# A change to a kernel

A Trainium2 kernel in raw Bass. Each change is traced through the code before it is run; then its result is given, and at the end why.

## The inputs

From the reference program:

~~~python
D_MODEL = 1024
BATCH = 1
SEQ = 2048
DEPTH = 1
DEC_BATCH = 8
DEC_SEQ = 8
PAST_LEN = 2048
PAGE_SIZE = 128
HEAD_DIM = 64
A_HEADS = 6
A_WIDTH = A_HEADS * HEAD_DIM
DILATED = ((128, 1), (512, 4), (2048, 16))
MAX_WINDOW = 2048
BAND_BLOCK = 128
LRU_BLOCKS = 6
LRU_BLOCK_DIM = 64
LRU_WIDTH = LRU_BLOCKS * LRU_BLOCK_DIM
CONV_W = 4
LRU_C = 8.0
C_HEADS = 6
C_KDIM = 128
C_VDIM = 64
C_KWIDTH = C_HEADS * C_KDIM
C_VWIDTH = C_HEADS * C_VDIM
C_CHUNK = 64
MIX_WIDTH = A_WIDTH + LRU_WIDTH + C_VWIDTH
SPLIT_SIZES = (A_WIDTH, A_WIDTH, A_WIDTH, A_WIDTH, LRU_WIDTH, LRU_WIDTH, C_KWIDTH, C_KWIDTH, C_VWIDTH, C_VWIDTH)
IN_WIDTH = sum(SPLIT_SIZES)
RMS_EPS = 1e-6
kernel_name = 'hybrid_dilated_rglru_hgrn2_step'
_drawn_inputs = setup_inputs
def setup_inputs(seed: int = 0) -> dict:
    key = jax.random.key(seed)
    ks = jax.random.split(key, 20)
    f32 = jnp.float32
    w_buf = min(MAX_WINDOW, PAST_LEN)
    nrm = lambda k, shape: jax.random.normal(k, shape, dtype=f32)
    return {
        'x_prompt': nrm(ks[0], (BATCH, SEQ, D_MODEL)),
        'x_sample': nrm(ks[1], (DEC_BATCH, DEC_SEQ, D_MODEL)),
        'cache_k_win': nrm(ks[2], (DEPTH, DEC_BATCH, w_buf, A_HEADS, HEAD_DIM)),
        'cache_v_win': nrm(ks[3], (DEPTH, DEC_BATCH, w_buf, A_HEADS, HEAD_DIM)),
        'state_conv': 0.5 * nrm(ks[4], (DEPTH, DEC_BATCH, CONV_W - 1, LRU_WIDTH)),
        'state_lru': 0.5 * nrm(ks[5], (DEPTH, DEC_BATCH, LRU_WIDTH)),
        'state_hgrn': 0.3 * nrm(ks[6], (DEPTH, DEC_BATCH, C_HEADS, C_KDIM, C_VDIM)),
        'norm_g': 1.0 + 0.02 * nrm(ks[7], (DEPTH, D_MODEL)),
        'w_in': nrm(ks[8], (DEPTH, D_MODEL, IN_WIDTH)) * D_MODEL ** -0.5,
        'conv_w': nrm(ks[9], (DEPTH, CONV_W, LRU_WIDTH)) * CONV_W ** -0.5,
        'conv_b': 0.01 * nrm(ks[10], (DEPTH, LRU_WIDTH)),
        'lru_w_a': nrm(ks[11], (DEPTH, LRU_BLOCKS, LRU_BLOCK_DIM, LRU_BLOCK_DIM)) * LRU_BLOCK_DIM ** -0.5,
        'lru_b_a': 0.01 * nrm(ks[12], (DEPTH, LRU_WIDTH)),
        'lru_w_x': nrm(ks[13], (DEPTH, LRU_BLOCKS, LRU_BLOCK_DIM, LRU_BLOCK_DIM)) * LRU_BLOCK_DIM ** -0.5,
        'lru_b_x': 0.01 * nrm(ks[14], (DEPTH, LRU_WIDTH)),
        'lru_lambda': jax.random.uniform(ks[15], (DEPTH, LRU_WIDTH), dtype=f32, minval=4.3, maxval=9.0),
        'hgrn_lb_logits': 0.1 * nrm(ks[16], (DEPTH, C_KWIDTH)),
        'hgrn_norm_g': 1.0 + 0.02 * nrm(ks[17], (DEPTH, C_VWIDTH)),
        'w_out': nrm(ks[18], (DEPTH, MIX_WIDTH, D_MODEL)) * MIX_WIDTH ** -0.5,
        'final_norm_g': 1.0 + 0.02 * nrm(ks[19], (D_MODEL,)),
    }
def setup_inputs(seed=0):
    import zlib
    import numpy as np
    out = dict(_drawn_inputs(seed))
    spreads = {}
    factors = {'state_hgrn': 4.867,
     'lru_b_a': 21.791,
     'lru_b_x': 23.594,
     'hgrn_norm_g': 25.771,
     'final_norm_g': 8.0,
     'cache_k_win': 6.073,
     'cache_v_win': 4.733}
    for name, (base, spread) in spreads.items():
        noise = np.random.default_rng([zlib.crc32(name.encode()), seed]).standard_normal(out[name].shape)
        drawn = base * np.exp(spread * noise) if base else spread * noise
        out[name] = jnp.asarray(drawn.astype(out[name].dtype))
    for name, factor in factors.items():
        out[name] = (out[name] * factor).astype(out[name].dtype)
    return out
~~~

## The kernel

This version passes the check below. Parts that the changes do not touch are left out, as marked.

~~~python
from contextlib import ExitStack, contextmanager
import itertools
import numpy as np
import concourse.bass as bass
from concourse import mybir
F32 = mybir.dt.float32
F32R = mybir.dt.float32r
I32 = mybir.dt.int32
ALU = mybir.AluOpType
ACT = mybir.ActivationFunctionType
AX_X = mybir.AxisListType.X
P = 128
D = 1024
KD = D // P
SEQ = 2048
NB, NT = 8, 8
NS = NB * NT
T = SEQ + NS
NTILE = SEQ // P
EPS = 1e-6
HD = 64
NH = 6
# ... lines 23 to 25 left out
NF = 21
# ... lines 27 to 30 left out
BASE = 0
DILATED = ((128, 1), (512, 4), (2048, 16))
SCALE = HD ** -0.5
NC = DILATED[1][1]
# ... lines 35 to 41 left out
    def __init__(self, eng, sem, base=0):
        self.eng, self.sem, self.n, self.base = eng, sem, 0, base
# ... lines 44 to 49 left out
def constants(nc, sem, con):
    made = sem("c_made")
    with nc.Block() as block:
        @block.gpsimd
        def _(pool):
# ... lines 55 to 103 left out
def front_schedule():
    order = [("v", 0, 0)]
    add = lambda *steps: order.extend(steps)
    split = lambda ci: add(("wh", ci, 0), ("wl", ci, 0))
    blocks = lambda k0, k1: add(*((s, 0, k) for s in ("th", "tl") for k in range(k0, k1)))
# ... lines 109 to 223 left out
def front(nc, sem, io, con, zf, zt, zs, mab, mt):
# ... lines 225 to 231 left out
    with ExitStack() as ctx:
# ... lines 233 to 281 left out
        bank = [ctx.enter_context(nc.psum_tensor(f"f_bank{b}", [P, 512], F32)) for b in range(3)]
# ... lines 283 to 301 left out
        S = {n: sem("f_" + n) for n in names}
# ... lines 303 to 345 left out
        blocks = lambda t, n, hs: t[:, 0:n].rearrange("p (c w) -> p c w", w=2 * hs)
# ... lines 347 to 353 left out
        def _(sp):
# ... lines 355 to 401 left out
            def load_v(v):
                h, g, t0, n, nt, _ = unit(v)
# ... lines 404 to 411 left out
            def load_gate(v):
                h, g, t0, n, nt, _ = unit(v)
# ... lines 414 to 432 left out
            for s in sched:
# ... lines 434 to 508 left out
                elif kind == "hg":
                    h, g, t0, n, nt, _ = unit(a)
# ... lines 511 to 525 left out
        def _(pool):
# ... lines 527 to 551 left out
            def level(v, l):
                h, g, t0, n, nt, _ = unit(v)
# ... lines 554 to 565 left out
            for kind, a, b in sched:
# ... lines 567 to 589 left out
                elif kind == "hd":
                    h, g, t0, n, nt, _ = unit(a)
# ... lines 592 to 603 left out
        def _(act):
            A = nc.scalar.activation
            def square(i):
                n = TTILES[i][1]
                act.wait_ge(x_in[i % NX], BASE + 16 * (i // NX + 1))
                if i >= NN:
                    act.wait_ge(S["turned"], BASE + 2 * (i - NN + 1))
                A(xn[i % NN][:n, :], xt[i % NX][:n, :], ACT.Square, accum_out=st[i % NN][:n, 0:1]).then_inc(S["squares"], 1)
            def high(i):
                t0, n = TTILES[i]
                for q in range(2):
                    act.wait_ge(S["turned"], BASE + 2 * i + q + 1)
                    src = tps[2 * (i % 2) + q][:].rearrange("p (k t) -> p k t", t=P)
                    A(normed(con, 0, slice(4 * q, 4 * q + 4), t0, n), src[:, :, :n], ACT.Copy).then_inc(S["h_hi"], 1)
# ... lines 618 to 624 left out
            def split_high(ci):
                act.wait_ge(S["w_scaled"], BASE + ci + 1)
                released(ci)
                A(hi(ci), raw(ci), ACT.Copy).then_inc(S["w_high"], 1)
            def split_high_t(tg, k):
# ... lines 630 to 635 left out
                A(blk(w_hi, k), t_raw(tg, k), ACT.Copy, scale=gk[:, k:k + 1]).then_inc(S["t_high"], 1)
            def out(s):
# ... lines 638 to 642 left out
                if kind == "t":
                    n = TTILES[s[2]][1]
                    r, used = stages[s]
                    if used:
                        act.wait_ge(z_store[r], BASE + 16 * used)
# ... lines 648 to 653 left out
                    else:
                        A(stage[r][:n, 0:AW], src[:n, 0:AW], ACT.Copy).then_inc(S["z_out"], 1)
# ... lines 656 to 659 left out
                if kind in "qa":
                    r, used = stages[s]
                    if used:
                        act.wait_ge(z_store[r], BASE + 16 * used)
                    if kind == "q":
                        act.wait_ge(S["k_low"], BASE + NFG * 3)
                        ins = A(by_class(s_high[:, :m]), in_turn(src[:, :m]), ACT.Copy)
                        if m < n:
                            ins = A(stage[r][:, m:n], src[:, m:n], ACT.Copy)
                        ins.then_inc(S["z_out"], 1)
# ... lines 670 to 672 left out
                elif kind == "k":
# ... lines 674 to 687 left out
                    A(by_class(s_high[:, :m]), in_turn(src[:, :m]), ACT.Copy).then_inc(S["z_out"], 1)
                elif kind == "g":
                    if c:
                        act.wait_ge(S["mixed"], BASE + NFG * (c - 1) + s[2] + 1)
                    A(gb[:, t0:t0 + n], src[:, :n], ACT.Copy).then_inc(S["z_out"], 1)
                else:
                    if c:
                        act.wait_ge(S["conv"], BASE + NFG * (c - 1) + min(s[2] + 2, NFG))
                    if t0 + n <= SEQ:
                        A(xpad[:, 3 + t0:3 + t0 + n], src[:, :n], ACT.Copy).then_inc(S["z_out"], 1)
                    else:
                        A(xpad[:, 3 + t0:XPAD], src[:, 0:TAIL], ACT.Copy)
                        A(smp[:, :, 3:11], seg(src), ACT.Copy).then_inc(S["z_out"], 1)
            def gates(u):
# ... lines 702 to 714 left out
                A(sq[:, :n], rg[:, :n], ACT.Tanh, scale=par[:, 7, c:c + 1]).then_inc(S["root"], 1)
                act.wait_ge(S["root"], BASE + 2 * u + 1)
                A(rg[:, :n], rg[:, :n], ACT.Exp, scale=par[:, 6, c:c + 1]).then_inc(S["decay"], 1)
# ... lines 718 to 730 left out
            def hgrn_gates(v):
                h, g, t0, n, nt, _ = unit(v)
# ... lines 733 to 742 left out
                A(key[:, :n], f[:, :n], ACT.Sigmoid, scale=-1.0).then_inc(S["f_out"], 1)
                A(kd[:, :n], c[:, :n], ACT.Sigmoid).then_inc(S["c_sig"], 1)
                nc.scalar.preload_act_table_set(LOG_EXP)
            def hgrn_logs(v):
                h, n, x = v // NFG, unit(v)[3], cum[v % 2]
                act.wait_ge(S["f_sig"], BASE + v + 1)
                A(x[:, :n], x[:, :n], ACT.Ln, bias=lbl[:, 3, h:h + 1], scale=lbl[:, 1, h:h + 1]).then_inc(S["log_g"], 1)
                act.wait_ge(S["f_out"], BASE + v + 1)
                A(rel[v % 2][:, :n], key[:, :n], ACT.Ln, bias=tiny[:, 0:1], scale=lbl[:, 1, h:h + 1]).then_inc(S["log_k"], 1)
            for s in sched:
# ... lines 753 to 769 left out
                elif kind == "s":
                    act.wait_ge(S["s_turned"], BASE + 1)
                    A(orow, tps[2][:OROWS, 0:AW], ACT.Copy).then_inc(S["s_copied"], 1)
# ... lines 773 to 778 left out
                elif kind == "hc1":
                    h, n = a // NFG, unit(a)[3]
                    act.wait_ge(S["log_k"], BASE + a + 1)
                    A(key[:, :n], key[:, :n], ACT.Copy, scale=lbl[:, 1, h:h + 1]).then_inc(S["gated"], 1)
                elif kind == "h1":
# ... lines 784 to 787 left out
                    A(gone[:, :n], key[:, :n], ACT.Identity, bias=con["one"][:, 0:1], scale=-1.0).then_inc(S["g_one"], 1)
# ... lines 789 to 803 left out
                elif kind == "hk":
# ... lines 805 to 808 left out
                    A(kdt[:, :n], kp[:, :n], ACT.Copy).then_inc(S["kd_copied"], 1)
# ... lines 810 to 816 left out
        def _(dve):
# ... lines 818 to 833 left out
            def scale(ci):
# ... lines 835 to 877 left out
            def convolve(u):
# ... lines 879 to 891 left out
                for j in range(4):
                    for m, (dst, src) in enumerate(parts):
                        if j == 0:
                            ins = V.tensor_scalar(dst, src(0), cw[:, c, 0:1], vec[:, c, 0:1], ALU.mult, ALU.add)
                        else:
                            ins = V.scalar_tensor_tensor(out=dst, in0=src(j), scalar=cw[:, c, j:j + 1], in1=dst,
# ... lines 898 to 905 left out
                else:
                    ins.then_inc(S["conv"], 1)
            def recur(u):
# ... lines 909 to 926 left out
                if g == NFG - 1:
                    own.mark(V.tensor_copy(hpo[:, c, :], h[:, TAIL - 1:TAIL]))
                    ins = V.tensor_copy(hso[:, c, :], seg(h)[:, :, NT - 1])
                    if c == NC3 - 1:
                        ins.then_inc(S["states"], 1)
# ... lines 932 to 940 left out
            def silu(s):
                i, n = place[s], FG[s[2]][1]
                z = stage[stages[s][0]][:, :n]
                dve.wait_ge(S["ga_sig"], BASE + gated.index(s) + 1)
# ... lines 945 to 965 left out
            def scan(v):
# ... lines 967 to 970 left out
                for j in range(nt):
                    b = x[:, j * P:(j + 1) * P]
                    ins = V.tensor_tensor_scan(b, con["one"][:, :], b, 0.0, ALU.mult, ALU.add)
                ins.then_inc(S["b_ready"], 1)
# ... lines 975 to 1021 left out
            def statistics(v):
# ... lines 1023 to 1026 left out
                if v:
                    dve.wait_ge(S["scaled"], BASE + v)
                V.tensor_scalar(mean[:, 1, 0:nt], mean[:, 0, 0:nt], 1.0 / HD, EPS, ALU.mult, ALU.add).then_inc(S["stat"], 1)
            def output(v):
                nt = unit(v)[4]
                o, w = v3(oc)[:, 0:nt, :], v3(sg)[:, 0:nt, :]
                dve.wait_ge(S["scaled"], BASE + v + 1)
# ... lines 1034 to 1108 left out
        def _(pe):
            def turn(i):
# ... lines 1111 to 1114 left out
                for q in range(2):
# ... lines 1116 to 1118 left out
                    mm.then_inc(S["turned"], 1)
            def bank_free(i):
# ... lines 1121 to 1126 left out
                elif kind == "a":
                    pe.wait_ge(S["ga_out"], BASE + gated.index(s) + 1)
# ... lines 1129 to 1135 left out
            def product(s, k0, k1):
                _, a, b = s
# ... lines 1138 to 1148 left out
            def tile_product(s):
                _, a, b = s
# ... lines 1151 to 1300 left out
CLS = SEQ // NC
SB = CLS // P
# ... lines 1303 to 1305 left out
    (w1, _), (w2, r2), (w3, r3) = DILATED
# ... lines 1307 to 1321 left out
        for step, kind in enumerate(("sk", "sm", "so")):
            at[s + step] = (kind, b)
    order = []
    for s in range(2 * NTILE):
        i, h = s // 2, s % 2
        kind, b = at.get(s, ("", 0))
# ... lines 1328 to 1353 left out
SCALES = [(0, 0, 0), (0, 0, 1), (0, 0, 2), (0, 1, 0), (1, 0, 0), (1, 1, 0), (0, 3, 0), (0, 2, 0), (1, 3, 0), (1, 2, 0)]
# ... lines 1355 to 1360 left out
def last_group(groups, h, i):
    return max(t for t, (g, blocks) in enumerate(groups) if g == h and any(b[0] == i for b in blocks))
def attend_schedule():
    units = [(h, i, far, m) for h in range(NH) for i in range(SB) for far in (1, 0) for m in range(NC)]
    groups = []
    for h in range(NH):
        rows = [[(i, far, a, j) for i in both for far in range(2) for a in range(NC) for j in block_keys(i, far, a)] for both in LANES]
        blocks = [b for pair in itertools.zip_longest(*rows) for b in pair if b]
        groups += [(h, blocks[b:b + 4]) for b in range(0, len(blocks), 4)]
# ... lines 1370 to 1372 left out
    order, made = [], 0
    for step in ("ha", "va", "vb", "hb", "va", "hp", "qa", "ht", "hc", "vb", "hd", "va", "vb", "hx", "va"):
        order.append(halves.pop(0) if step[0] == "v" else (step, 0))
    order.append(("qa", 1))
# ... lines 1377 to 1379 left out
    for h in range(NH):
        hgrn.setdefault(5 + h, []).append(("ho", h))
        if h < NH - 2:
            hgrn.setdefault(6 + h, []).append(("hj", h + 2))
    later = {0: [("hu", 0)], 1: [("hu", 1), ("hv", 2)], 3: [("hu", 2), ("hv", 3)], 4: [("hu", 3), ("hv", 4)],
             6: [("hu", 4), ("hv", 5)], 8: [("hu", 5)], 9: [("hs", 0)]}
    def turn():
        nonlocal made
        order.append(("t", made))
        if made >= 2:
            order.append(("o", made - 2))
        if made - 3 in ends:
            order.append(("f", ends.index(made - 3)))
        made += 1
    for u in range(len(units)):
        h, k = u // per, u % per
        order.append(("u", u))
        if h == 0 and k % 2:
            order += hgrn.get(k // 2, [])
            if halves:
                order.append(halves.pop(0))
            if k + 1 == per:
                assert not halves
                order += [("ve", 0), ("qa", 2), ("qa", 3)]
        if h == 1:
            order += later.get(k, [])
        if h and h + 1 < NH:
            order += {2: [("lk", h + 1)], 12: [("qn", 2 * h + 2)], 18: [("lv", 1)] * (h == 1), 22: [("qn", 2 * h + 3)]}.get(k, [])
# ... lines 1408 to 1413 stand in the diff
        while done >= 0 and made < done // per * gper + done % per * gper // per + 1:
            turn()
    left = (NH - 1) * gper - made
    for n in range(left):
# ... lines 1418 to 1423 stand in the diff
            order.append(("pw", n - 4))
        if n == 11:
            order.append(("pm", 0))
        if n == 16:
            order.append(("pt", 0))
        if made == len(groups):
            break
        turn()
    order += [("o", made - 2), ("o", made - 1), ("f", len(ends) - 1)]
    return units, groups, ends, order + project_schedule()
def attend_project(nc, sem, io, con, zf, zt, zs, mt, mab):
    units, groups, ends, order = attend_schedule()
# ... lines 1436 to 1439 left out
    (_, _), (_, _), (w3, r3) = DILATED
    MM = P // NT
    FJ = FAR // r3 // MM
# ... lines 1443 to 1447 left out
    R, USED = 3 * QR, 2 * QR + 2 * NT
# ... lines 1449 to 1452 left out
    with ExitStack() as ctx:
# ... lines 1454 to 1457 left out
        class Place:
            def __init__(self, at, words):
                self.at, self.words, self.used = ROOM + 4 * at, words, 0
                assert self.at + 4 * words <= ROOM_END
            def again(self):
                self.used = 0
                return self
            def tile(self, name, shape, dt=F32):
                size = -(-int(np.prod(shape[1:])) // 8) * 8
                assert self.used + size <= self.words, (name, self.used, size, self.words)
                self.used += size
                return nc.alloc_sbuf_tensor_at("a_" + name, shape, dt, offset=self.at + 4 * (self.used - size))
# ... lines 1470 to 1474 left out
        probs1, turned, scaled = Place(HTAIL, 9216), Place(HTAIL + 9216, 2048), Place(HTAIL + 11264, 2048)
        assert HTAIL + 13312 == FREE and done0 + 14336 == HTAIL
        keys, rest, masks, gatez = Place(FREE, 10240), Place(FREE + 10240, 1456), Place(FREE + 11696, 768), Place(FREE + 12464, 512)
        khi, klo = ([keys.tile(n + "0", [P, SEQ], F32R), keys1.tile(n + "1", [P, SEQ], F32R)] for n in ("khi", "klo"))
        qst = [keys.tile(f"qst{p}", [P, SEQ], F32R) for p in range(2)]
        qn = [c.tile(f"qn{p}", [P, SEQ], F32R) for p, c in enumerate((keys, scaled))]
        pfs, pna, pnb = [], [], []
        for p, c in enumerate((probs0, probs1)):
            f0, f1 = c.tile(f"pf{p}0", [P, NC, P]), c.tile(f"pf{p}1", [P, NC, 2 * P])
            pna.append(c.tile(f"pna{p}", [P, 2, 2 * P]))
            f3 = c.tile(f"pf{p}3", [P, NC, 4 * P])
            pnb.append(c.tile(f"pnb{p}", [P, NTILE - 2, 2 * P]))
            pfs.append([f0, f1, c.tile(f"pf{p}2", [P, NC, 3 * P]), f3])
        vn, vf = ([c.tile(f"{n}{p}", [P, NTILE, P]) for p, c in enumerate((vals0, vals1))] for n in ("vn", "vf"))
        pt = [turned.tile(f"pt{r}", [P, 4 * P]) for r in range(4)]
        gs = [gates0.tile("gs0", [P, SEQ]), gates1.tile("gs1", [P, SEQ])]
        oa = [outs.tile(f"oa{p}", [P, CLS]) for p in range(2)]
        fmask, nmask = masks.tile("fmask", [P, CLS]), masks.tile("nmask", [P, 2 * P])
        pcol, pcf = rest.tile("pcol", [P, 2], I32), rest.tile("pcf", [P, 3])
        sn, sf = [rest.tile(f"sn{p}", [P, 2, NTILE]) for p in range(2)], [rest.tile(f"sf{p}", [P, NC, 2, SB]) for p in range(2)]
        quarter, unit_row = rest.tile("quarter", [P, NC]), rest.tile("unit_row", [P, QR])
        exch = rest.tile("exch", [P, NC * NC * 2 * SB])
        mix = rest.tile("mix", [P, 6, NC, SB])
        wt = [rest.tile(f"wt{p}", [P, 2, NTILE]) for p in range(2)]
        bank_s, bank_t, bank_x, bank_o = [ps(f"s{b}") for b in range(3)], [ps(f"t{b}") for b in range(2)], ps("x"), ps("o", 1024)
        sp_, tp, xp, op = bank_s, bank_t, bank_x, [bank_o[:, b * 512:(b + 1) * 512] for b in range(2)]
        k_in = [sem(f"a_k_in{p}") for p in range(2)]
        q_in = [sem(f"a_q_in{p}") for p in range(2)]
        v_in = [sem(f"a_v_in{p}") for p in range(2)]
# ... lines 1504 to 1510 stand in the diff
        members = lambda t: t.rearrange("p (i a) -> p a i", a=NC)
        quad = lambda a: slice(a * QR, (a + 1) * QR)
        def width(u):
            h, i, far, m = units[u]
            return P * (i + 1) if far else (P if i == m == 0 else 2 * P)
        def near_block(h, j):
            return pna[h % 2][:, j, :] if j < 2 else pnb[h % 2][:, j - 2, :]
        def probs(u):
            h, i, far, m = units[u]
            if far:
                return pfs[h % 2][i][:, m, 0:width(u)]
            return near_block(h, NC * i + m)[:, 0:width(u)]
        def stat(u, k):
            h, i, far, m = units[u]
            if far:
                return sf[h % 2][:, m, k, i:i + 1]
            return sn[h % 2][:, k, NC * i + m:NC * i + m + 1]
        def prob_block(h, block):
            i, far, m, j = block
            if far:
                return pfs[h % 2][i][:, m, j * P:(j + 1) * P]
# ... lines 1532 to 1540 stand in the diff
            eng.wait_ge(S["copied_" + mine], BASE + owner[:t + 1].count(mine))
        def evacuate(eng, t, mine):
            if owner[t] != mine:
                return
            w = len(groups[t][1]) * P
            eng.wait_ge(S["turned"], BASE + t + 1)
            if t >= 4:
                eng.wait_ge(S["used"], BASE + t - 3)
            if mine == "a":
                nc.scalar.activation(pt[t % 4][:, :w], tp[t % 2][:, :w], ACT.Copy).then_inc(S["copied_a"], 1)
            else:
                nc.vector.tensor_copy(pt[t % 4][:, :w], tp[t % 2][:, :w]).then_inc(S["copied_v"], 1)
# ... lines 1553 to 1562 left out
        lev_at = late.used
        h_lev = [late.tile(f"h_lev{l}", [P, W]) for l in LV]
        late.used = lev_at
# ... lines 1566 to 1571 left out
        H = {x: sem("h_" + x) for x in ("windows", "f_in", "q_in", "v_in", "s_in", "const", "sig", "gated",
                                        "log_g", "q_ready", "log_k", "b_ready", "key", "exp_b", "dif_l", "exp_l", "qd_r", "vb_r", "g_last",
                                        "diff", "expd", "xlev", "pairs", "taken", "kd_turned", "kd_copied", "o_sum", "us", "s_new",
                                        "squared", "stat", "scaled", "normed", "out", "held", "stored")}
# ... lines 1576 to 1586 left out
        def tile_out(eng, j):
            eng.wait_ge(VS["sum"], BASE + j - J0 + 1)
        def probs_free(eng, u):
            h, i, far, m = units[u]
# ... lines 1591 to 1598 left out
        def bank_h_free(eng, kind, n):
            e = ring_h.index((kind, n))
            if e >= 2:
                kind, n = ring_h[e - 2]
                eng.wait_ge(H[{"P": "taken", "K": "kd_copied", "U": "s_new"}[kind]], BASE + n + 1)
        def hgrn_over(eng):
            eng.wait_ge(H["us"], BASE + NH)
            eng.wait_ge(H["s_new"], BASE + NH)
            eng.wait_ge(H["out"], BASE + 1)
# ... lines 1608 to 1644 left out
        for kind, b in order:
# ... lines 1646 to 1659 left out
        def read(eng, kind, b):
            name, value = {"T": ("q_tok", 1), "K0": ("kt_a", 2 * b + 1), "K1": ("kt_v", b + 1),
                           "K2": ("kt_a", 2 * b + 2), "N": ("p_near", 2 * b + 2), "F": ("p_far", 3 * (b + 1)), "B": ("out", 2 * b + 2)}[kind]
            eng.wait_ge(Z[name], BASE + value)
# ... lines 1664 to 1667 left out
        def all_scored(eng):
            eng.wait_ge(S["scores"], BASE + len(units))
        def all_shifted(eng):
            eng.wait_ge(S["shifted"], BASE + len(units))
        def turned_of(eng, h):
            eng.wait_ge(S["turned"], BASE + ends[2 * h + 1] + 1)
        def used_of(eng, h):
            eng.wait_ge(S["used"], BASE + ends[2 * h + 1] + 1)
        def final_of(eng, h):
            eng.wait_ge(S["final"], BASE + 2 * (h + 1))
        def stored(eng, n):
            eng.wait_ge(store[n % 2], BASE + 32 * (n // 2 + 1))
# ... lines 1680 to 1685 left out
        def _(sp):
            def load_split(h):
                p, rows = h % 2, lambda part: zs[part + h * HD:part + (h + 1) * HD, :]
                for d, part in enumerate((SQH, SQL)):
                    sp.dma_start(qst[p][d * HD:(d + 1) * HD, :].bitcast(F32), rows(part)).then_inc(q_in[p], 16)
                for dst, part in ((khi[p], SKH), (klo[p], SKL)):
                    for d in range(2):
                        sp.dma_start(dst[d * HD:(d + 1) * HD, :].bitcast(F32), rows(part)).then_inc(k_in[p], 16)
            def load_v(c):
                cols = slice(TV + c * P, TV + (c + 1) * P)
                for g in range(NC):
# ... lines 1697 to 1699 left out
                    sp.dma_start(vf[c % 2][:, g * SB:(g + 1) * SB, :], src).then_inc(v_in[c % 2], 16)
            def load_g(c):
                for hp in range(2):
                    row = (ZGA + c) * P + hp * HD
                    blocks = zf[row:row + HD, 0:SEQ].rearrange("p (s t) -> p s t", t=CLS)
                    for lane, (i0, i1) in enumerate(LANES):
                        dst = gs[c % 2][lane * HD:(lane + 1) * HD, hp * 2 * CLS:(hp + 1) * 2 * CLS].rearrange("p (s t) -> p s t", t=CLS)
                        sp.dma_start(dst, blocks[:, i0:i1 + 1:i1 - i0, :]).then_inc(g_in[c % 2], 16)
# ... lines 1708 to 1739 left out
            sp.dma_start(heads(h_fc), zf[ZFC * P:(ZFC + NH) * P, SEQ:T].rearrange("(h p) t -> p h t", p=P)).then_inc(H["f_in"], 16)
            sp.dma_start(heads(h_qr), zf[ZQC * P:(ZQC + NH) * P, SEQ:T].rearrange("(h p) t -> p h t", p=P)).then_inc(H["q_in"], 16)
# ... lines 1742 to 1744 left out
            for kind, n in order:
                if kind == "lk":
                    if n == 1:
                        tile_out(sp, J0 + 6)
                        sp.wait_ge(S["masks"], BASE + 1)
# ... lines 1750 to 1777 left out
                elif kind == "f":
                    h, step = n // 2, n % 2
                    sp.wait_ge(S["final"], BASE + n + 1)
# ... lines 1781 to 1811 left out
                elif kind == "pp" and n == 0:
                    used_of(sp, NH - 1)
                    for dst, z in ((qs, ZQ), (ks, ZK), (ga, ZGA)):
                        sp.dma_start(dst[:], zf[z * P:(z + 3) * P, SEQ:T].rearrange("(c p) t -> p c t", p=P)).then_inc(Z["par_in"], 16)
# ... lines 1816 to 1835 left out
                elif kind == "ph":
                    sp.wait_ge(Z["final"], BASE + n + 1)
# ... lines 1838 to 1846 left out
        def _(pool):
# ... lines 1848 to 1872 left out
            for kind, n in order:
# ... lines 1874 to 1900 left out
                                    h_rowm[:].unsqueeze(2).to_broadcast([NS, NB, HD]), ALU.mult).then_inc(H["vb_r"], 1)
                elif kind == "hr":
                    pool.wait_ge(H["stat"], BASE + 2)
                    G.tensor_tensor(h_small[:, 2, :], h_small[:, 1, :], con["mhalf"][:NS, 0:1].to_broadcast([NS, NH]),
                                    ALU.pow).then_inc(H["scaled"], 1)
                elif kind == "t":
                    h = groups[n][0]
# ... lines 1908 to 1918 stand in the diff
                        _, ms, w = p.shape
                        by_row = wt[h % 2][:, far, :].rearrange("p (m i) -> p m i", i=SB)[:, m0:m0 + ms, i]
                        G.tensor_tensor(p, p, by_row.unsqueeze(2).to_broadcast([P, ms, w]), ALU.mult).then_inc(S["scaled"], 1)
                elif kind == "si":
                    turned_of(pool, NH - 1)
                    used_of(pool, NH - 1)
                    final_of(pool, NH - 1)
                    G.iota(tcol[:, 0:1], pattern=[[0, 1]], base=0, channel_multiplier=1).then_inc(Z["made"], 1)
# ... lines 1927 to 1942 left out
        def _(act):
            A = nc.scalar.activation
            def near_keys(b, pr):
                act.wait_ge(Z["k_turned"], BASE + 3 * b + pr + 1)
                if b:
                    act.wait_ge(Z["near"], BASE + b)
                else:
                    act.wait_ge(Z["masked"], BASE + masked_all)
                A(kt[:, pr, :], bank(f"K{pr}", b)[:], ACT.Copy).then_inc(Z["kt_a"], 1)
            for kind, n in order:
                if kind == "qa":
# ... lines 1954 to 1958 left out
                    A(tiles, src, ACT.Copy).then_inc(S["q_first"], 1)
                elif kind == "ha":
                    act.wait_ge(H["f_in"], BASE + 16)
                    A(h_gg[:], h_fc[:], ACT.Sigmoid).then_inc(H["sig"], 1)
                    A(h_kk[:], h_fc[:], ACT.Sigmoid, scale=-1.0).then_inc(H["sig"], 1)
                    act.wait_ge(H["q_in"], BASE + 16)
                    A(h_sq[:], h_qr[:], ACT.Sigmoid).then_inc(H["sig"], 1)
                elif kind == "vb":
# ... lines 1967 to 1970 left out
                    A(stage[j % 2][:rows, :], v_bank[j % 2][:rows, 0:AW], ACT.Copy).then_inc(VS["out"], 1)
                elif kind == "hc":
                    act.wait_ge(H["sig"], BASE + 1)
                    for h in range(NH):
                        ins = A(heads(h_bb)[:, h, :], heads(h_gg)[:, h, :], ACT.Ln, bias=h_lbl[:, 3, h:h + 1], scale=h_lbl[:, 1, h:h + 1])
                    ins.then_inc(H["log_g"], 1)
# ... lines 1977 to 1987 left out
                elif kind == "hz":
                    for part, (h0, h1) in enumerate(((0, 4), (4, NH))):
                        act.wait_ge(H["kd_turned"], BASE + part + 1)
                        A(h_kdt[:, h0 * P:h1 * P], bank_h("K", part)[:NS, 0:(h1 - h0) * P], ACT.Copy).then_inc(H["kd_copied"], 1)
                elif kind == "hq":
                    act.wait_ge(H["o_sum"], BASE + NH)
                    A(h_sqo[:], h_op[:NS, 0:AW], ACT.Square).then_inc(H["squared"], 1)
                elif kind == "u":
                    act.wait_ge(S["shifted"], BASE + n + 1)
                    A(probs(n), probs(n), ACT.Exp, bias=stat(n, 0), scale=-1.0, accum_out=stat(n, 1)).then_inc(S["exped"], 1)
# ... lines 1998 to 2003 stand in the diff
                    evacuate(act, n, "a")
                elif kind == "pw":
                    act.wait_ge(w_in[n % WR], BASE + 16 * (n // WR + 1))
                    all_scored(act)
                    A(whi[:, n, :], wraw[n % WR][:], ACT.Copy).then_inc(Z["w_hi"], 1)
                elif kind == "pt":
                    act.wait_ge(Z["turned"], BASE + n + 1)
                    if n >= 2:
                        act.wait_ge(Z["lo"], BASE + n - 1)
                    w = rows_of(n)
                    A(mf[n % 2][:, :, :w], mp[:, 0:AW].rearrange("p (k t) -> p k t", t=P)[:, :, :w], ACT.Copy).then_inc(Z["copied"], 1)
                elif kind == "sq":
# ... lines 2016 to 2018 left out
                    A(qtok[:], bank("T", 0)[:NS, 0:AW], ACT.Copy).then_inc(Z["q_tok"], 1)
# ... lines 2020 to 2022 left out
                elif kind == "sx":
                    act.wait_ge(Z["shifted"], BASE + n + 1)
                    A(prob[:], prob[:], ACT.Exp, bias=sums[:, 0:1], scale=-1.0, accum_out=sums[:, 1:2]).then_inc(Z["exped"], 1)
                elif kind == "sm":
                    act.wait_ge(Z["p_near_t"], BASE + n + 1)
                    src = bank("N", n)
                    A(by_pair(ptt[:, FJ:KT, :]), own_columns(src[:, 0:NJ * R]), ACT.Copy).then_inc(Z["p_near"], 1)
                    A(by_pair(ptt[:NT, KT:KT + 1, :]), own_columns(src[:NT, NJ * R:(NJ + 1) * R]), ACT.Copy).then_inc(Z["p_near"], 1)
# ... lines 2031 to 2035 left out
        def _(dve):
# ... lines 2037 to 2049 left out
            V.memset(exch[:], 0.0).then_inc(S["masks"], 1)
# ... lines 2051 to 2055 left out
            def far_stats(h):
                dve.wait_ge(S["exped"], BASE + PER * (h + 1))
                if h == 0:
                    dve.wait_ge(S["masks"], BASE + 1)
                else:
                    dve.wait_ge(S["back_in"], BASE + h)
                spread(sf[h % 2][:].rearrange("p g k i -> p g (k i)"), 2 * SB).then_inc(S["far_out"], 1)
            def merge(h):
                p = h % 2
                nm, nl = members(sn[p][:, 0, :]), members(sn[p][:, 1, :])
                fm, fl = (xp[:, 0:NC * 2 * SB].rearrange("p (a k i) -> p k a i", a=NC, k=2)[:, k] for k in range(2))
                dve.wait_ge(S["far_in"], BASE + h + 1)
                own.link(V.tensor_tensor(mix[:, 0], nm, fm, ALU.min))
                own.mark(V.tensor_tensor(mix[:, 1], mix[:, 0], nm, ALU.subtract))
                V.tensor_tensor(mix[:, 2], mix[:, 0], fm, ALU.subtract).then_inc(S["apart"], 1)
                dve.wait_ge(S["expw"], BASE + h + 1)
                own.mark(V.tensor_tensor(mix[:, 3], nl, mix[:, 1], ALU.mult))
                own.link(V.tensor_tensor(mix[:, 4], fl, mix[:, 2], ALU.mult))
                own.link(V.tensor_tensor(mix[:, 3], mix[:, 3], mix[:, 4], ALU.add))
                own.link(V.reciprocal(mix[:, 5], mix[:, 3]))
                if h >= 2:
                    dve.wait_ge(S["scaled"], BASE + len(SCALES) * (h - 1))
                own.mark(V.tensor_tensor(wt[p][:, 0, :].rearrange("p (a i) -> p a i", a=NC), mix[:, 1], mix[:, 5], ALU.mult))
                own.link(V.tensor_tensor(mix[:, 4], mix[:, 2], mix[:, 5], ALU.mult))
                spread(mix[:, 4], SB).then_inc(S["back_out"], 1)
            ready, masked = Chain(dve, Z["ready"]), Chain(dve, Z["masked"])
            ident = con["ident"]
            def take(j):
                dve.wait_ge(H["pairs"], BASE + j + 1)
                if j:
                    dve.wait_ge(H["taken"], BASE + j)
                m = h_mask[j - 1][:] if j else ident[:NS, 0:NS]
                hold(dve, H["held"])
                V.copy_predicated(h_attn[:], m.bitcast(I32).unsqueeze(1).to_broadcast([NS, NH, NS]),
                                  heads(bank_h("P", j)[:NS, :])).then_inc(H["taken"], 1)
            def split_mixed(i):
# ... lines 2092 to 2105 left out
                for k, (src, a, b, low) in enumerate(parts):
                    dve.wait_ge(Z["hi"], BASE + 2 * i + k + 1)
                    ins = V.tensor_tensor(low[:, :, :n], src, mhi[p][:, a:b, :n], ALU.subtract)
                ins.then_inc(Z["lo"], 1)
            for kind, n in order:
                if kind == "u":
                    h, i, far, m = units[n]
                    w = width(n)
                    dve.wait_ge(S["scores"], BASE + n + 1)
                    if h >= 2:
                        dve.wait_ge(S["turned"], BASE + last_group(groups, h - 2, i) + 1)
                    probs_free(dve, n)
                    mask = fmask[:, CLS - w:] if far else nmask[:, 2 * P - w:]
                    hold(dve, S["held"])
                    V.tensor_tensor_reduce(out=probs(n), in0=sp_[n % 3][:, :w], in1=mask, scale=-SCALE, scalar=1.0e30,
# ... lines 2121 to 2152 left out
                elif kind == "hu":
# ... lines 2154 to 2157 left out
                    for b in range(NB):
                        s, u = h_s[:, b, hv(n)], bank_h("U", n)[:, b * HD:(b + 1) * HD]
                        ins = V.scalar_tensor_tensor(out=s, in0=s, scalar=h_gl[:, b * NH + n:b * NH + n + 1], in1=u,
                                                     op0=ALU.mult, op1=ALU.add)
                    ins.then_inc(H["s_new"], 1)
# ... lines 2163 to 2167 left out
                elif kind == "hn":
                    dve.wait_ge(H["scaled"], BASE + 1)
# ... lines 2170 to 2178 left out
                elif kind == "z":
                    dve.wait_ge(S["back_in"], BASE + n + 1)
                    V.tensor_copy(wt[n % 2][:, 1, :], xp[:, 64:64 + NTILE]).then_inc(S["weights"], 1)
                elif kind == "t":
                    evacuate(dve, n, "v")
                elif kind == "f":
                    h, step = n // 2, n % 2
                    g0 = (2 * (h % 2) + step) * CLS
                    dve.wait_ge(S["used"], BASE + ends[n] + 1)
# ... lines 2188 to 2190 left out
                    V.tensor_tensor(natural(oa[n % 2][:]), cls(op[n % 2]),
                                    natural(gs[h // 2 % 2][:, g0:g0 + CLS]), ALU.mult).then_inc(S["final"], 1)
# ... lines 2193 to 2220 left out
                elif kind == "ss":
# ... lines 2222 to 2228 left out
                    V.tensor_tensor(far_rows[:, :, 0:2 * NT].rearrange("p x (a t) -> p x a t", t=NT),
                                    sfar[:].rearrange("p (x a) -> p x a", a=2).unsqueeze(3).to_broadcast([P, FJ * 3, 2, NT]),
                                    sel8[:].unsqueeze(1).unsqueeze(1).to_broadcast([P, FJ * 3, 2, NT]), ALU.mult).then_inc(Z["apart"], 1)
                elif kind == "sk":
                    dve.wait_ge(Z["k_turned"], BASE + 3 * n + 2)
                    if n:
                        dve.wait_ge(Z["near"], BASE + n)
                    V.tensor_copy(kt[:, 1, :], bank("K1", n)[:]).then_inc(Z["kt_v"], 1)
                elif kind == "sc":
                    dve.wait_ge(Z["near"], BASE + n + 1)
# ... lines 2239 to 2249 left out
                elif kind == "sm":
                    dve.wait_ge(Z["p_far_t"], BASE + n + 1)
                    blocks = bank("F", n)[:, 0:FJ * USED].rearrange("p (j r) -> p j r", r=USED)
# ... lines 2253 to 2286 left out
                elif kind == "ph":
# ... lines 2288 to 2291 left out
                    V.scalar_tensor_tensor(out=yy[p][:w, :], in0=yy[p][:w, :], scalar=small[p][:w, 2:3], in1=gfin[:w, :],
                                           op0=ALU.mult, op1=ALU.mult).then_inc(Z["final"], 1)
        @block.tensor
        def _(pe):
# ... lines 2296 to 2301 left out
            def score(b, pr):
                rows = slice(pr * QR, (pr + 1) * QR)
                mm = nc.tensor.matmul(scr[rows, 0:NEAR], qbd[:, b, rows], kt[:, pr, :], start=True, stop=True)
                if pr == 2:
                    mm.then_inc(Z["near"], 1)
# ... lines 2307 to 2310 left out
            def far_scores(b):
                pe.wait_ge(Z["apart"], BASE + b + 1)
# ... lines 2313 to 2321 left out
            for kind, n in order:
                if kind == "u":
                    h, i, far, m = units[n]
# ... lines 2325 to 2353 left out
                elif kind == "hk":
                    pe.wait_ge(H["exp_l"], BASE + 1)
                    for part, heads_of in enumerate((range(4), range(4, NH))):
                        bank_h_free(pe, "K", part)
                        for c, h in enumerate(heads_of):
                            mm = nc.tensor.transpose(bank_h("K", part)[:NS, hw(c)], h_kd[:, hn(h)], ident[:, :])
                        mm.then_inc(H["kd_turned"], 1)
                elif kind == "ho":
# ... lines 2362 to 2366 left out
                    blocks = h_qdb[n % 2][:, 0:NB * NS].rearrange("p (b t) -> p b t", t=NS)
                    nc.tensor.matmul(h_op[:NS, hv(n)], h_attn[:, n, :], h_vv[:, hv(n)], start=True, stop=False)
                    for b in range(NB):
                        mm = nc.tensor.matmul(h_op[:NS, hv(n)], blocks[:, b, :], h_s[:, b, hv(n)], start=False, stop=(b == NB - 1))
# ... lines 2371 to 2387 left out
                elif kind == "x":
                    if n == 0:
                        pe.wait_ge(H["out"], BASE + 1)
                    pe.wait_ge(S["far_out"], BASE + n + 1)
                    for c in range(NC):
                        mm = nc.tensor.matmul(xp[quad(c), 0:NC * 2 * SB], unit_row[:], exch[:, c * NC * 2 * SB:(c + 1) * NC * 2 * SB],
                                              start=True, stop=True)
                    mm.then_inc(S["far_in"], 1)
                elif kind == "z":
                    pe.wait_ge(S["back_out"], BASE + n + 1)
                    if n:
                        pe.wait_ge(S["weights"], BASE + n)
                    for c in range(NC):
                        mm = nc.tensor.matmul(xp[quad(c), 64:64 + NC * SB], unit_row[:], exch[:, c * NC * SB:(c + 1) * NC * SB],
                                              start=True, stop=True)
# ... lines 2403 to 2409 stand in the diff
                        hgrn_over(pe)
                    for c, blk in enumerate(blocks):
                        mm = nc.tensor.transpose(tp[n % 2][:, c * P:(c + 1) * P], prob_block(h, blk), ident[:])
                    mm.then_inc(S["turned"], 1)
                elif kind == "o":
                    h, blocks = groups[n]
                    hp, c2 = h % 2, h // 2
# ... lines 2417 to 2419 left out
                    if blocks[0] == first_block(0):
                        pe.wait_ge(v_in[c2 % 2], BASE + 16 * 2 * NC * (c2 // 2 + 1))
                    begun = [2 * h + STEP[blk[0]] for blk in blocks if blk == first_block(blk[0])]
                    if begun and max(begun) >= 2:
                        pe.wait_ge(S["final"], BASE + max(begun) - 1)
                    copied(pe, n)
                    for c, blk in enumerate(blocks):
                        i, far, m, j = blk
                        acc = op[STEP[i]][LANE[i] * HD:(LANE[i] + 1) * HD, :]
                        if far:
                            out = acc[:, m * P:(m + 1) * P]
                            val = vf[c2 % 2][:, m * SB + j, heads_cols]
# ... lines 2432 to 2436 left out
                    mm.then_inc(S["used"], 1)
# ... lines 2438 to 2466 left out
                elif kind == "so":
# ... lines 2468 to 2472 left out
                    else:
                        pe.wait_ge(S["weights"], BASE + NH)
# ... lines 2475 to 2484 left out
                elif kind == "pt":
# ... lines 2486 to 2493 left out
                    mm.then_inc(Z["turned"], 1)
# ... lines 2495 to 2516 left out
    before = nc.snapshot_sems()
# ... lines 2518 to 2520 left out
def build(nc, io, upto=99):
    with ExitStack() as ctx:
        scratch = lambda n, sh: io[n] if n in io else nc.dram_tensor(n, sh, F32, kind=io.get("scratch", "Internal")).ap()
        zf = scratch("zf", (NF * P, T))
# ... lines 2525 to 2528 left out
        con = {
            "ident": ctx.enter_context(nc.sbuf_tensor("c_ident", [P, P], F32)),
            "one": ctx.enter_context(nc.sbuf_tensor("c_one", [P, P], F32)),
# ... lines 2532 to 2535 left out
        con["lbl"] = ctx.enter_context(nc.sbuf_tensor("c_lbl", [P, 4, NH], F32))
# ... lines 2537 to 2541 left out
        if upto in (1, 99):
            with semaphores(nc) as sem:
                front(nc, sem, io, con, zf, zt, zs, mab, mt)
        if upto in (4, 99):
            with semaphores(nc) as sem:
                attend_project(nc, sem, io, con, zf, zt, zs, mt, mab)
# ... lines 2548 to 2577 left out
    for own, shape, _ in _OUTS:
# ... lines 2579 to 2582 left out
~~~

## The check

Each version is built for the chip and then run in the instruction-level simulator with its race detector on. The run must end, and the outputs must be finite and agree with the reference within bounds. A version can fail by a data race, a semaphore race, a deadlock, NaN or inf, wrong values, a read of memory that it has not written, or a refusal by the build. The simulator fills memory that was never written with NaN and refuses most reads of bytes that still belong to an earlier tile.

## Change 1, to the kernel above

~~~diff
--- before.py
+++ after.py
@@ -1408,6 +1408,8 @@
         merged, spread = (2, 5) if h == 1 else (1, 4)
         if h and k in (merged, spread):
             order.append(("x" if k == merged else "z", h - 1))
+        if h and k in (5, 6, 7, 9):
+            order.append(("zf", 4 * (h - 1) + (5, 6, 7, 9).index(k)))
         if k + 1 == per:
             order.append(("w", h))
         done = u + 1 - per - LEAD
@@ -1418,6 +1420,7 @@
         turn()
         if n in (1, 3):
             order.append(("x" if n == 1 else "z", NH - 1))
+        order.extend(("zf", 4 * (NH - 1) + x) for x in {3: (0,), 4: (1,), 5: (2, 3)}.get(n, ()))
     order.append(("pl", 0))
     for n in itertools.count():
         if 4 <= n < 4 + KM:
@@ -1504,7 +1507,7 @@
         g_in = [sem(f"a_g_in{p}") for p in range(2)]
         store = [sem(f"a_store{p}") for p in range(2)]
         S = {n: sem("a_" + n) for n in ("iota", "mask", "q_first", "q_near", "scores", "shifted", "exped", "own",
-                                        "masks", "far_out", "far_in", "back_out", "back_in", "apart", "expw", "weights", "scaled", "turned", "copied_a", "copied_v", "used", "final",
+                                        "masks", "far_out", "far_in", "back_out", "back_in", "apart", "expw", "weights", "scaled", "far_scaled", "turned", "copied_a", "copied_v", "used", "final",
                                         "held")}
         cls = lambda t: t.rearrange("p (g i) -> p g i", g=NC)
         natural = lambda t: t.rearrange("p (i g) -> p g i", g=NC)
@@ -1532,9 +1535,14 @@
             own = NC * i + m
             c = P * (j - max(own - 1, 0))
             return near_block(h, own)[:, c:c + P]
-        def scaled_by(h, i, far, m):
-            part = min(m, 2) if (far, i) == (0, 0) else 0
-            return len(SCALES) * h + SCALES.index((far, i, part)) + 1
+        NEARS, FARS = [s for s in SCALES if not s[0]], [s for s in SCALES if s[0]]
+        def scaled_blocks(eng, h, blocks):
+            scales = [(far, i, min(m, 2) if (far, i) == (0, 0) else 0) for i, far, m, _ in blocks]
+            near, far = [s for s in scales if not s[0]], [s for s in scales if s[0]]
+            if near:
+                eng.wait_ge(S["scaled"], BASE + len(NEARS) * h + max(NEARS.index(s) for s in near) + 1)
+            if far:
+                eng.wait_ge(S["far_scaled"], BASE + len(FARS) * h + max(FARS.index(s) for s in far) + 1)
         owner = ["v" if t % 4 == 3 else "a" for t in range(len(groups))]
         def copied(eng, t):
             mine = owner[t]
@@ -1908,11 +1916,8 @@
                     if n and groups[n - 1][0] == h:
                         continue
                     pool.wait_ge(S["back_out"], BASE + h + 1)
-                    for far, i, part in SCALES:
-                        if far:
-                            pool.wait_ge(S["weights"], BASE + h + 1)
-                            p, m0 = pfs[h % 2][i][:], 0
-                        elif i == 0:
+                    for far, i, part in NEARS:
+                        if i == 0:
                             p, m0 = ((pna[h % 2][:, 0:1, 0:P], 0), (pna[h % 2][:, 1:2, :], 1), (pnb[h % 2][:, 0:2, :], 2))[part]
                         else:
                             p, m0 = pnb[h % 2][:, NC * i - 2:NC * (i + 1) - 2, :], 0
@@ -1998,6 +2003,13 @@
                 elif kind == "x":
                     act.wait_ge(S["apart"], BASE + n + 1)
                     A(mix[:, 1:3, :, :], mix[:, 1:3, :, :], ACT.Exp).then_inc(S["expw"], 1)
+                elif kind == "zf":
+                    h, i = n // len(FARS), FARS[n % len(FARS)][1]
+                    act.wait_ge(S["weights"], BASE + h + 1)
+                    for m in range(NC):
+                        p = pfs[h % 2][i][:, m, :]
+                        ins = A(p, p, ACT.Copy, scale=wt[h % 2][:, 1, m * SB + i:m * SB + i + 1])
+                    ins.then_inc(S["far_scaled"], 1)
                 elif kind == "t":
                     if n == 0:
                         tile_out(act, XTILES - 1)
@@ -2403,7 +2415,7 @@
                     mm.then_inc(S["back_in"], 1)
                 elif kind == "t":
                     h, blocks = groups[n]
-                    pe.wait_ge(S["scaled"], BASE + max(scaled_by(h, i, far, m) for i, far, m, _ in blocks))
+                    scaled_blocks(pe, h, blocks)
                     if n >= 2:
                         copied(pe, n - 2)
                     elif n == 0:
~~~

### Trace

1. The diff, hunk by hunk.
   - `attend_schedule`, unit loop: adds `("zf", 4 * (h - 1) + ...)` at k = 5, 6, 7, 9 for h ≥ 1.
   - `attend_schedule`, tail loop: adds the four `zf` steps of the last head at n = 3, 4, 5.
   - Semaphore list: adds `far_scaled`.
   - `scaled_by` is replaced by `NEARS`, `FARS` and `scaled_blocks`, which waits on `scaled` and `far_scaled` separately.
   - GpSimd `t`: the loop runs over `NEARS` only. The far branch and its `S["weights"]` wait go.
   - ScalarE: a new `zf` step scales `pfs[h % 2][i]` in place by `wt[h % 2][:, 1, ...]` and increments `far_scaled`.
   - TensorE `t`: calls `scaled_blocks`.

2. The counts. `SCALES` holds (0,0,0), (0,0,1), (0,0,2), (0,1,0), (1,0,0), (1,1,0), (0,3,0), (0,2,0), (1,3,0), (1,2,0), ten in all with `far` first. `NEARS` takes the six with far = 0. `FARS` takes (1,0,0), (1,1,0), (1,3,0), (1,2,0), so i runs 0, 1, 3, 2. The factor 4 in the schedule equals `len(FARS)`, and `h, i = n // len(FARS), FARS[n % len(FARS)][1]` decodes n = 0 to (0, 0), n = 6 to (1, 3), and n = 23 to (5, 2). The tail gives 20, 21, 22, 23. Every head gets four steps, so `far_scaled` ends at 24.

3. The `zf` operands. `p = pfs[h % 2][i][:, m, :]` is [128, 128(i+1)] in SBUF. The scale column is `wt[h % 2][:, 1, m * SB + i]`, with NC = 4 and SB = 2048/4/128 = 4, so the index reaches at most 15 of 16. The removed code used `p (m i)` with i=SB for the same element. A [P,1] scale is an ACTIVATE operand by the Trainium skill's ScalarE page, and the kernel already writes `ACT.Copy, scale=lbl[...]`. The operands are legal.

4. Is the far weight written before `zf` reads it? `V.tensor_copy(wt[n % 2][:, 1, :], xp[:, 64:64 + NTILE]).then_inc(S["weights"], 1)` is the writer, and `act.wait_ge(S["weights"], BASE + h + 1)` asks for head h's increment. For h = 0 that is 1, for h = 5 it is 6, made by `z` of NH - 1 at n = 3. In order, `z` of head 0 stands at k = 5 just before `zf` 0. This read is ordered.

5. Can `zf` touch probabilities before they are finished? The weights of head h come after `far_stats(h)`, which waits `exped` for all `PER` units of the head. Head h's exponentials have thus completed. The readers on TensorE wait for `far_scaled` through `scaled_blocks`: `max(FARS.index(s)) + 1` within the head, matching the ScalarE order i = 0, 1, 3, 2. In (far, i, part) the function rebuilds the tuple in `SCALES` order, part 0 for far blocks, so `index` finds it. That side closes.

6. Can `z` of head h + 2 overwrite `wt` row 1 while `zf` of head h reads it? VectorE's `u` for h + 2 waits `turned` of head h's last group with that i, and the transposes waited on `far_scaled`. Those units precede `z` of h + 2 on VectorE. Closed.

7. Who else counts `S["scaled"]`? GpSimd now increments it once per entry of `NEARS`: 6 per head, so 6, 12, 18, 24, 30, 36 after heads 0 to 5. The old total per head was 10. `scaled_blocks` uses `len(NEARS) * h`, consistent. But `merge`, which no hunk alters, holds:
   `if h >= 2: dve.wait_ge(S["scaled"], BASE + len(SCALES) * (h - 1))`.
   `len(SCALES)` is still 10. The question is whether 10(h - 1) is reachable when each merge runs.

8. Run it with BASE = 0.
   - h = 2 waits for 10. Heads 0 and 1 supply 12, and GpSimd's loop for head 1 waits only `back_out` ≥ 2, made by `merge(1)`. It is reachable.
   - h = 3 waits for 20. Heads 0 to 2 supply 18. The nineteenth increment is the first of head 3, and GpSimd does it only after `pool.wait_ge(S["back_out"], BASE + h + 1)`, which is `back_out` ≥ 4.
   - The fourth `back_out` increment is `spread(mix[:, 4], SB).then_inc(S["back_out"], 1)` at the end of `merge(3)`, below the wait for 20 in the same VectorE stream.
   So VectorE waits for GpSimd and GpSimd waits for VectorE. Even without that cycle, h = 5 would ask for 40 against a final total of 36.

9. Could some left-out line increment `scaled`? The only printed increment of `S["scaled"]` in `attend_project` is the GpSimd one; `H["scaled"]` is another semaphore and so is the `scaled` of `front`. Before the change the value 10(h - 1) matched ten increments per head exactly, so no extra increment existed then, and the diff adds none.

10. Could an earlier stall come from ScalarE? Its `t` step waits `turned`, whose transposes may need a `zf` later in the ScalarE queue. `LEAD` and `LANES` are left out, so where the first far group falls cannot be settled; it would be a hang as well.

11. GpSimd lost the `weights` wait. The near branch reads `wt` row 0, written in `merge` before `back_out`, which is still awaited, so its loss harms nothing.

12. Weighing. The new ScalarE accesses are ordered by `weights` and `far_scaled`. The fault lies in the untouched threshold in `merge`: at h = 3 it asks for 20 when 18 can exist. It holds on every schedule, and no printed race or bad value comes before it. The run is expected to stop in a deadlock at the fourth head.

Verdict before the run: it deadlocks (chance of passing: 2 in 100).

### Result

The version deadlocked.

~~~text
DeadlockException: Deadlock detected!
simulate(): machine quiescent with 16 timeline(s) still parked — deadlock:
  Core 0: DVE waits for PL, PL waits for DVE.
  Core 0: DVE is stuck at I-19295 (TensorTensor, kernel.py:2090): a_s
~~~

## Trying a fix

Steps 7 and 8 found it: DVE waiting for PL and PL for DVE is their cycle, and the stuck TensorTensor, I-19295 at kernel.py:2090, fits the `wt` product behind `merge`'s wait; `a_s` is cut. The threshold must count GpSimd's six increments per head, `len(NEARS)`.

~~~diff
--- before.py
+++ after.py
@@ -2087,5 +2087,5 @@
                 own.link(V.reciprocal(mix[:, 5], mix[:, 3]))
                 if h >= 2:
-                    dve.wait_ge(S["scaled"], BASE + len(SCALES) * (h - 1))
+                    dve.wait_ge(S["scaled"], BASE + len(NEARS) * (h - 1))
                 own.mark(V.tensor_tensor(wt[p][:, 0, :].rearrange("p (a i) -> p a i", a=NC), mix[:, 1], mix[:, 5], ALU.mult))
                 own.link(V.tensor_tensor(mix[:, 4], mix[:, 2], mix[:, 5], ALU.mult))
~~~

`merge` now asks for 6, 12, 18 and 24 at h = 2 to 5, each supplied by heads up to h - 2, which protects row 0 of `wt`. Row 1 stays ordered through `far_scaled`, the transposes and VectorE's `turned` waits. The main risk is the tail: if the left-out `LEAD` gives fewer than six turns there, some `zf` steps would be missing. The printed schedule makes that unlikely. Chance of passing: 88 in 100.

The patched version passed the check.

The passing run confirms that `len(NEARS) * (h - 1)` ends the deadlock, and that the new `zf` steps then complete with agreeing outputs; the patched version was not run on a chip. The patch cures the fault, adds no order and gives up no part of the change. The forecast's tail risk rested on the left-out `LEAD`; missing `zf` steps would leave the last head's far transposes short of `far_scaled`, so the pass settles it.

## Why change 1 failed

A wait for a count has to follow the number of increments that its semaphore gets per round. The rule is the code's own semaphore arithmetic: before the change, ten increments per head made `len(SCALES) * (h - 1)` exactly the end of head h - 2, which kept `merge` from overwriting `wt` while GpSimd still read it. A chip would hang too: the debugging page of the Trainium skill lists unsatisfiable semaphore waits as a cause of hangs.

The trace in hindsight. Steps 7 and 8 decided it, and the message confirms the cycle between the two engines. Step 10 left open whether ScalarE could stall first, resting on the omitted `LEAD` and `LANES`; the message names DVE and PL, and the patched version passes with the same `zf` placement, which settles that doubt. Step 9 rested partly on omitted lines, and the deadlock bears it out.

To carry over. When part of a loop's increments moves to another engine and semaphore, recount every wait on the old semaphore, including those in functions the diff leaves alone, using the new number of increments per round.
